# A change to a kernel

A Trainium2 kernel in Tile. Each change is traced through the code before it is run; then its result is given, and at the end why.

## The inputs

From the reference program:

~~~python
D_MODEL = 1024
BATCH = 1
SEQ = 1024
DEPTH = 1
CHUNK = 64
HEAD_DIM = 64
M_HEADS = 4
R_HEADS = 6
W_HEADS = 6
M_WIDTH = M_HEADS * HEAD_DIM
R_WIDTH = R_HEADS * HEAD_DIM
W_WIDTH = W_HEADS * HEAD_DIM
MIX_WIDTH = M_WIDTH + R_WIDTH + W_WIDTH
CONV_WIDTH = 4
W_LORA = 64
A_LORA = 64
G_LORA = 128
D_FF = -(-8 * D_MODEL // (3 * 256)) * 256
M_COLS = 4 * M_WIDTH + 2 * M_HEADS
R_COLS = 4 * R_WIDTH
W_COLS = 3 * W_WIDTH + W_LORA + A_LORA + G_LORA
P_COLS = M_COLS + R_COLS + W_COLS
RMS_EPS = 1e-6
HEAD_LN_EPS = 1e-5
RWKV_LN_EPS = 64e-5
ROPE_BASE = 10000.0
M_INIT = -1e30
kernel_name = "hybrid_mlstm_retention_rwkv7_trunk"
_first_inputs = setup_inputs
_narrow_inputs = setup_inputs
~~~

The reference program's inputs, by name, type and shape:

~~~text
x: float32 [1, 1024, 1024]
w_in: float32 [1, 1024, 3976]
ln1_g: float32 [1, 1024]
ln2_g: float32 [1, 1024]
lnf_g: float32 [1024]
m_conv: float32 [1, 4, 512]
m_b_i: float32 [1, 4]
m_b_f: float32 [1, 4]
m_ln_g: float32 [1, 256]
rw_mu: float32 [1, 1408]
rw_w0: float32 [1, 384]
rw_w_up: float32 [1, 64, 384]
rw_a0: float32 [1, 384]
rw_a_up: float32 [1, 64, 384]
rw_g_up: float32 [1, 128, 384]
rw_k_k: float32 [1, 384]
rw_k_a: float32 [1, 384]
rw_r_k: float32 [1, 384]
rw_ln_g: float32 [1, 384]
rw_ln_b: float32 [1, 384]
w_out: float32 [1, 1024, 1024]
w_gate: float32 [1, 1024, 2816]
w_up: float32 [1, 1024, 2816]
w_down: float32 [1, 2816, 1024]
~~~

## The kernel

This version passes the check below. Parts that the changes do not touch are left out, as marked.

~~~python
import math
from contextlib import ExitStack
from itertools import islice
import numpy as np
import concourse.bass as bass
import concourse.tile as tile
from concourse import mybir
from concourse._compat import with_exitstack
F32 = mybir.dt.float32
F32R = mybir.dt.float32r
AF = mybir.ActivationFunctionType
ALU = mybir.AluOpType
AX = mybir.AxisListType
PSUM = bass.MemoryType.PSUM
DRAM = bass.MemoryType.DRAM
P = 128
T = 1024
D = 1024
HF = 512
KT = 8
DH = 64
NC64 = 16
D_FF = 2816
FT = D_FF // P
EDEC = math.exp(-0.5)
M_INIT = -1e30
RMS_EPS = 1e-6
VEC = {}
# ... lines 29 to 35 left out
NVEC = _n
CST = {}
# ... lines 38 to 44 left out
NCST = _n
@with_exitstack
def trunk_kernel(ctx: ExitStack, tc: tile.TileContext, a: dict, out: bass.AP):
    nc = tc.nc
    V, S, G, PE, SY = nc.vector, nc.scalar, nc.gpsimd, nc.tensor, nc.sync
    const = ctx.enter_context(tc.tile_pool(name="const", bufs=1))
    act = ctx.enter_context(tc.tile_pool(name="act", bufs=4))
    dram = ctx.enter_context(tc.tile_pool(name="dram", bufs=1, space=DRAM))
    WRAW, WHL = 3, 4
    wp = ctx.enter_context(tc.tile_pool(name="wp", bufs=1))
    ev = ctx.enter_context(tc.tile_pool(name="ev", bufs=4))
    ps_a = ctx.enter_context(tc.tile_pool(name="ps_a", bufs=3, space=PSUM))
    ps_m = ctx.enter_context(tc.tile_pool(name="ps_m", bufs=3, space=PSUM))
    ps_c = ctx.enter_context(tc.tile_pool(name="ps_c", bufs=2, space=PSUM))
    def acc_tile():
        return ps_a.tile([P, HF], F32, name="acc", tag="acc")
    def misc_tile():
        return ps_m.tile([P, HF], F32, name="misc", tag="misc")
    def chain_tile():
        return ps_c.tile([P, HF], F32, name="chain", tag="chain")
    vec = const.tile([P, NVEC], F32, name="vec")
    SY.dma_start(out=vec, in_=a["vec"])
    def vc(name, i=0):
        lo = VEC[name][0] + i
        return vec[:, lo:lo + 1]
    def cc(name):
        lo, hi = CST[name]
        return cst[:, lo:hi]
    def split_hi(hi, src, scale=1.0):
        S.activation(hi, src, AF.Copy, scale=scale)
    def split_lo(lo, src, hi, eng=None):
        (eng or V).tensor_tensor(lo, src, hi.bitcast(F32), ALU.subtract)
    def w_tile(k, n, name, dtype, bufs):
        return wp.tile([P, 528], dtype, name=name, tag=name, bufs=bufs)[:, 0:k * n].rearrange("p (k c) -> p k c", k=k)
    def w_part(src):
        raw = w_tile(*src.shape[1:], "wraw", F32, WRAW)
        SY.dma_start(out=raw, in_=src)
        return raw
    def w_split(raw, eng=None):
        hi, lo = (w_tile(*raw.shape[1:], n, F32R, WHL) for n in ("whi", "wlo"))
        split_hi(hi, raw)
        split_lo(lo, raw, hi, eng)
        return [(hi[:, j, :], lo[:, j, :]) for j in range(hi.shape[1])]
    def split_parts(parts, eng=None):
        return [w for p in parts for w in w_split(p, eng)]
    def load_w(src, eng=None):
        return split_parts([w_part(src[:, k:k + 4]) for k in (0, 4)], eng)
    def three(ps, w, xh, xl, ks=range(KT)):
        for k in ks:
            hi, lo = w[k]
            PE.matmul(ps, lhsT=hi, rhs=xh[:, k, :], start=(k == 0), stop=False)
            PE.matmul(ps, lhsT=hi, rhs=xl[:, k, :], start=False, stop=False)
            PE.matmul(ps, lhsT=lo, rhs=xh[:, k, :], start=False, stop=(k == KT - 1))
    clock, events = [0.0], {}
    def signal(name, after=0.0):
        events[name] = clock[0] + after
    def weave(gens, sharing):
        live = [[0.0, None, g] for g in gens + sharing]
# ... lines 103 to 120 left out
    QUARTERS = (range(0, 2), range(2, 4), range(4, 6), range(6, 8))
    PART = 6 * 0.214
    def rms_stats(pool, acc, ntt, tag, dst):
        ps = misc_tile()
        for t in range(ntt):
            for j, s in enumerate(acc):
                PE.matmul(ps[:, t:t + 1], lhsT=s[:, t * P:(t + 1) * P], rhs=ones1, start=(j == 0), stop=(j == len(acc) - 1))
        ms = pool.tile([P, KT], F32, name="ms", tag=f"ms{tag}")
        V.tensor_scalar(ms[:, :ntt], ps[:, :ntt], 1.0 / D, RMS_EPS, ALU.mult, ALU.add)
        G.tensor_tensor(dst[:, :ntt], ms[:, :ntt], neghalf[:, :ntt], ALU.pow)
    def rms_expand(ps, rstd, t0, n):
        for t in range(n):
            PE.matmul(ps[:, t * P:(t + 1) * P], lhsT=rstd[:, t0 + t:t0 + t + 1].broadcast_to([P, P]),
                      rhs=ident, start=True, stop=True)
    two = (0, 1)
    ym_dram = [dram.tile([HF, 256], F32, name=f"ym_dram{h}", tag=f"ym_dram{h}") for h in two]
    yw_dram = [dram.tile([2, P, HF], F32, name=f"yw_dram{h}", tag=f"yw_dram{h}") for h in two]
    gate_dram = [dram.tile([6, P, HF], F32, name=f"gate_dram{h}", tag=f"gate_dram{h}") for h in two]
    add_dram = [dram.tile([3, P, HF], F32, name=f"add_dram{h}", tag=f"add_dram{h}") for h in two]
    mqk_dram = [dram.tile([4, P, HF], F32, name=f"mqk_dram{h}", tag=f"mqk_dram{h}") for h in two]
    v_dram = [dram.tile([HF, 2048], F32, name=f"v_dram{h}", tag=f"v_dram{h}") for h in two]
    GT = const.tile([P, 2, KT, 4], F32, name="GT")
    rstd = const.tile([P, KT], F32, name="rstd_x")
    rdec = const.tile([P, KT, 6], F32, name="rdec")
    rhalf = const.tile([P, KT], F32, name="rhalf")
    RS = const.tile([P, T], F32, name="RS")
    def rows_of(q):
        return slice(q * 64, (q + 1) * 64)
    big = ctx.enter_context(tc.tile_pool(name="big", bufs=2))
    ph1 = ctx.enter_context(ExitStack())
    sb = ph1.enter_context(tc.tile_pool(name="sb", bufs=1, reuse_waits="tile"))
    at = ph1.enter_context(tc.tile_pool(name="at", bufs=1, reuse_waits="tile"))
    NT = 9
    LAT = 0.93
    CHAIN, INV, ATT, NORM, MIX = 3.51, 20.16, 3.09, 3.26, 1.28
    def tmp(shape=None, name="t"):
        t = sb.tile([P, 520], F32, name=name, tag="t", bufs=NT)
        if shape is None:
            return t[:, 0:HF]
        n = int(np.prod(shape[1:]))
        v = t[:shape[0], 0:n]
        if len(shape) == 3:
            v = v.rearrange("p (a b) -> p a b", b=shape[2])
        return v
    def etmp(n=HF, name="e"):
        return ev.tile([P, 516], F32, name=name, tag="ev")[:, 0:n]
    xh, xl = zip(*([act.tile([P, KT, HF], F32R, name="act", tag="act") for _ in two] for _ in two))
    raw = [big.tile([P, KT, HF], F32, name="x_raw", tag="E") for _ in two]
    cst = const.tile([P, NCST], F32, name="cst")
    def load_x(h, k, n=2):
        SY.dma_start(out=raw[h][:, k:k + n], in_=a["xT"][:, k:k + n, h * HF:(h + 1) * HF])
    def w_cm(idx):
        return [w_part(a["w_cm"][idx][:, k:k + 4]) for k in (0, 4)]
# ... lines 174 to 181 left out
    first += [w_cm(2), [sb.tile([P, KT, P], F32, name="first_w", tag="kb")]]
# ... lines 183 to 186 left out
    neghalf = const.tile([P, 16], F32, name="neghalf")
    G.memset(neghalf, -0.5)
    ones1 = const.tile([P, 1], F32, name="ones1")
    S.activation(ones1, neghalf[:, 0:1], AF.Copy, scale=-2.0)
    omu = const.tile([P, 11], F32, name="omu")
    V.tensor_scalar(omu, vec[:, VEC["mu"][0]:VEC["mu"][1]], -1.0, 1.0, ALU.mult, ALU.add)
    hka = const.tile([P, 3], F32, name="hka")
    V.tensor_scalar(hka, vec[:, VEC["k_a"][0]:VEC["k_a"][1]], 0.5, None, ALU.mult)
    oka = const.tile([P, 3], F32, name="oka")
    V.tensor_scalar(oka, vec[:, VEC["k_a"][0]:VEC["k_a"][1]], -0.5, 1.0, ALU.mult, ALU.add)
    hw0 = const.tile([P, 3], F32, name="hw0")
    V.tensor_scalar(hw0, vec[:, VEC["w0"][0]:VEC["w0"][1]], 0.5, None, ALU.mult)
    ha0 = const.tile([P, 3], F32, name="ha0")
    V.tensor_scalar(ha0, vec[:, VEC["a0"][0]:VEC["a0"][1]], 0.5, None, ALU.mult)
    up = sb.tile([P, 384], F32, name="up", tag="up")
    SY.dma_start(out=up, in_=a["wa_up"])
    sums = [[tmp(name="sqa") for _ in two] for _ in two]
    def split_x(h, k):
        xt, hi = raw[h][:, k, :], xh[h][:, k, :]
        S.activation(hi, xt, AF.Copy, scale=vc("ln1_g", k))
        V.scalar_tensor_tensor(xl[h][:, k, :], in0=xt, scalar=vc("ln1_g", k), in1=hi.bitcast(F32),
                               op0=ALU.mult, op1=ALU.subtract)
    def square_x(h, k):
        xt, acc = raw[h][:, k, :], sums[h][k % 2]
        sq = tmp(name="sq") if k > 1 else acc
        S.activation(sq, xt, AF.Square)
        if k > 1:
            (V if k % 2 else G).tensor_tensor(acc, acc, sq, ALU.add)
    def x_steps():
        for k in range(KT):
            if k < 4:
                square_x(0, 2 * k)
                square_x(0, 2 * k + 1)
            split_x(1, k)
            if k > 3:
                square_x(1, k - 4)
            yield
        for k in range(4, KT):
            square_x(1, k)
            yield
    def scale_x():
        h = len(scaled)
        scaled.append(h)
        rms_stats(sb, sums[h], 4, "a", rstd[:, 4 * h:4 * h + 4])
        ps = misc_tile()
        rms_expand(ps, rstd, 4 * h, 4)
        S.copy(out=RS[:, h * HF:(h + 1) * HF], in_=ps)
        if h:
            G.tensor_scalar(rhalf, rstd, 0.5, None, ALU.mult)
            G.tensor_tensor(rdec, rstd.unsqueeze(2).broadcast_to([P, KT, 6]),
                            cc("kdec").unsqueeze(1).broadcast_to([P, KT, 6]), ALU.mult)
# ... lines 238 to 245 left out
    w_hi, w_lo = (sb.tile([P, KT, P], F32R, name="first_hl", tag="X", bufs=2) for _ in two)
# ... lines 247 to 249 left out
    def proj(*tiles, ws=None, between=iter(())):
        ws = ws or [load_w(a["w_cm"][idx], V) for idx, _ in tiles]
        for h in range(2):
            for (idx, done), w in zip(tiles, ws):
                ps = acc_tile()
                for ks in QUARTERS:
                    three(ps, w, xh[h], xl[h], ks)
                    next(between, None)
                    if ks.stop < KT:
                        yield PART, 0.0, True
                done(h, ps)
                yield (PART, 0.0, True) if h == 0 or w is not ws[-1] else (PART, 0.0)
    def evict(ps, h, dst):
        if h == len(scaled):
            scale_x()
        V.tensor_tensor(dst, ps, RS[:, h * HF:(h + 1) * HF], ALU.mult)
    carries = sb.tile([P, 11], F32, name="carry", tag="carry")
# ... lines 267 to 282 left out
    wa = []
    def take_wa(h, m):
        S.activation(m[0:64, :], m[0:64, :], AF.Tanh)
        wa.append(m)
    rkv = {}
    def rwkv_proj():
        rp = lambda: tmp((P, HF + 1), "rp")
        tiles = [shift_mix(0, rp, lambda: sb.tile([P, HF], F32, name="wa", tag="wa", bufs=2), take_wa)]
        for i in range(3):
            if i:
                yield f"taken{i - 1}"
            for n, j in (("r", 2), ("k", 5), ("v", 8)):
                def take(h, m, n=n, i=i):
                    rkv[n, i, h] = m
                    if n == "v":
                        signal(f"rkv{i}{h}", 1.5)
                tiles.append(shift_mix(j + i, rp, tmp, take))
            if i == 0:
                yield from proj(*tiles[:3], ws=first, between=x_steps())
# ... lines 302 to 307 left out
    def rwkv_prep():
        for i in range(3):
            for h in range(2):
                yield f"rkv{i}{h}"
                if i:
                    yield f"chain{i - 1}{h}"
                yield from rwkv_half(i, h, *(rkv[n, i, h] for n in "rkv"))
    def rwkv_half(i, h, r, k, v):
        ch = slice(i * P, (i + 1) * P)
        pa = misc_tile()
        PE.matmul(pa, lhsT=up[64:128, ch], rhs=wa[h][64:128, :], start=True, stop=True)
        th = tmp(name="th")
        S.activation(th, pa, AF.Tanh, scale=0.5, bias=ha0[:, i:i + 1])
        kk = tmp(name="kk")
        S.activation(kk, k, AF.Copy, scale=vc("k_k", i))
        t1 = tmp(name="t1")
        S.activation(t1, kk, AF.Square)
        pn = misc_tile()
        for t in range(4):
            PE.matmul(pn[:, 2 * t:2 * t + 2], lhsT=t1[:, t * P:(t + 1) * P], rhs=cc("ind"), start=True, stop=True)
        rn = sb.tile([P, 8], F32, name="rn", tag="rn")
        V.tensor_scalar(rn, pn[:, 0:8], 1e-24, None, ALU.max)
        G.tensor_tensor(rn, rn, neghalf[:, 0:8], ALU.pow)
        yield 0.9, 3.0
        S.activation(t1, th, AF.Identity, scale=hka[:, i:i + 1], bias=oka[:, i:i + 1])
        V.tensor_tensor(k, k, t1, ALU.mult)
        V.scalar_tensor_tensor(t1, in0=r, scalar=vc("r_k", i), in1=k, op0=ALU.mult, op1=ALU.mult)
        pb = misc_tile()
        PE.matmul(pb, lhsT=cc("bones"), rhs=t1, start=True, stop=True)
        V.tensor_tensor(t1, pb, v, ALU.mult)
        S.activation(t1, t1, AF.Identity, bias=vc("ln_b", i))
        SY.dma_start(out=add_dram[h][i], in_=t1)
        X = sb.tile([P, 8, 2, 64], F32, name="X", tag="X", bufs=2)
        pt = misc_tile()
        for t in range(4):
            PE.matmul(pt[:, t * P:(t + 1) * P], lhsT=v[:, t * P:(t + 1) * P], rhs=cc("center"), start=True, stop=True)
        p4 = pt.rearrange("p (t q d) -> p t q d", t=4, q=2)
        S.copy(out=X[64:128, 1::2, 0, :], in_=p4[64:128, :, 0, :])
        S.copy(out=X[0:64, 0::2, 1, :], in_=p4[0:64, :, 1, :])
        S.copy(out=X[64:128, 0::2, 0, :], in_=p4[0:64, :, 0, :])
        S.copy(out=X[0:64, 1::2, 1, :], in_=p4[64:128, :, 1, :])
        pw = misc_tile()
        PE.matmul(pw, lhsT=up[0:64, ch], rhs=wa[h][0:64, :], start=True, stop=True)
        cs = tmp(name="cs")
        S.activation(cs, pw, AF.Tanh, scale=0.5, bias=hw0[:, i:i + 1])
        V.tensor_scalar(cs, cs, 0.5, 0.5, ALU.mult, ALU.add)
        for z in (slice(z, z + P) for z in range(0, HF, P)):
            V.tensor_tensor_scan(cs[:, z], data0=cc("reset"), data1=cs[:, z], initial=0.0, op0=ALU.mult, op1=ALU.add)
        er = tmp((P, 8, 65), "er")
        G.memset(er[:, :, 0:1], 1.0)
        S.activation(er[:, :, 1:65], c3(cs), AF.Exp, scale=-EDEC)
        ek = cs
        S.activation(ek, cs, AF.Exp, scale=EDEC)
        if h:
            signal(f"taken{i}", 3.0)
        yield 2.6, 5.0
        pe = misc_tile()
        for t in range(4):
            for q in range(2):
                PE.matmul(pe[rows_of(q), t * P:(t + 1) * P],
                          lhsT=rn[:, 2 * t + q:2 * t + q + 1].broadcast_to([P, 64]), rhs=ident,
                          start=True, stop=True)
# ... lines 370 to 372 left out
        E = big.tile([P, 8, 2, 256], F32, name="E", tag="E")
        kb = sb.tile([P, 8, 2, 64], F32, name="kb", tag="kb")
        for q in range(2):
            rows = rows_of(q)
            V.tensor_tensor(kb[rows, :, q, :], c3(th)[rows], c3(ek)[rows], ALU.mult)
            V.tensor_tensor(kb[rows, :, 1 - q, :], c3(k)[rows], c3(ek)[rows], ALU.mult)
            V.tensor_tensor(E[rows, :, q, 128:192], c3(kk)[rows], er[rows, :, 0:64], ALU.mult)
            G.tensor_tensor(E[rows, :, q, 192:256], c3(r)[rows], er[rows, :, 1:65], ALU.mult)
        yield 0.9, 5.5
        for q in range(2):
            rows, orow = rows_of(q), rows_of(1 - q)
            for c0 in range(0, 8, 4):
                pgm = misc_tile()
                g4 = pgm.rearrange("p (c x) -> p c x", c=4)
                for c in range(4):
                    PE.matmul(g4[:, c, :], lhsT=kb[rows, c0 + c, :, :].rearrange("p a t -> p (a t)"),
                              rhs=E[rows, c0 + c, q, 128:256], start=True, stop=True)
                cs4 = slice(c0, c0 + 4)
                msk = cc("mask_k").unsqueeze(1).broadcast_to([P, 4, 64])
                V.tensor_tensor(E[orow, cs4, q, 192:256], g4[rows, :, 0:64], msk[rows], ALU.mult)
                V.tensor_tensor(E[orow, cs4, q, 128:192], g4[orow, :, 0:64], msk[orow], ALU.mult)
                V.tensor_tensor(E[:, cs4, q, 64:128], g4[:, :, 64:128],
                                cc("mask_r").unsqueeze(1).broadcast_to([P, 4, 64]), ALU.mult)
        dl = sb.tile([P, 8], F32, name="dl", tag="dl", bufs=3)
# ... lines 397 to 401 left out
        V.tensor_tensor(kb, kb, er[:, :, 64:65].unsqueeze(3).broadcast_to([P, 8, 2, 64]), ALU.mult)
        for c0 in range(0, 8, 4):
            pt = misc_tile()
            for c in range(4):
                PE.transpose(out=pt[:, c * P:(c + 1) * P], in_=kb[:, c0 + c, :, :].rearrange("p a t -> p (a t)"),
                             identity=ident)
            S.copy(out=E[:, c0:c0 + 4, :, 0:64], in_=pt.rearrange("p (c q d) -> p c q d", c=4, q=2))
        hv[i, h] = dict(E=E, X=X, dl=dl)
        signal(f"prep{i}{h}", 1.0)
# ... lines 411 to 414 left out
    def rwkv_inverse_issue(i, h, E):
        ab_d = dram.tile([2, 2, 8, 32, 32], F32, name="ab_d", tag=f"ab_d{i}{h}")
        for q in range(2):
            for b in range(2):
                SY.dma_start(out=ab_d[b, q].rearrange("c s t -> s c t"), in_=E[blk(q, b), :, q, col(b)])
        return ab_d
    def rwkv_inverse():
        for i in range(3):
            for h in range(2):
                yield f"ab{i}{h}"
                E, ab_d = hv_E[i, h]
                MN = sb.tile([P, 32, 32], F32, name="MN", tag="MN")
                R = sb.tile([P, 8, 32], F32, name="R", tag="R")
# ... lines 428 to 432 left out
                tv = ev.tile([P, 516], F32, name="rt", tag="ev")[:, 0:480].rearrange("p (s t) -> p s t", t=32)
                V.tensor_tensor(tv, mf[:, 34:34 + 15 * 66:66].unsqueeze(2).broadcast_to([P, 15, 32]), MN[:, 2:31:2], ALU.mult)
                V.tensor_tensor(MN[:, 1:30:2], MN[:, 1:30:2], tv, ALU.add)
                for u in range(1, 31, 2):
                    n, w = (u + 4) // 4, 31 - u
                    tv = sb.tile([P, 256], F32, name="rt", tag="tq", bufs=2)[:, 0:2 * n * w].rearrange("p (s j t) -> p s j t", j=2, t=w)
# ... lines 439 to 443 left out
                r_d = dram.tile([2, 2, 8, 32, 32], F32, name="r_d", tag=f"r_d{i}{h}")
# ... lines 445 to 448 left out
                T11, Q = (sb.tile([P, 8, 32], F32, name="tq", tag="tq", bufs=2) for _ in two)
# ... lines 450 to 471 left out
    def rwkv_chain():
        for i in range(3):
            yield from rwkv_chain_pair(i)
    def rwkv_chain_pair(i):
        st = None
        for h in range(2):
            yield f"inv{i}{h}"
            yield f"prep{i}{h}"
            E, X, dl = (hv[i, h][n] for n in ("E", "X", "dl"))
            for c in range(8):
                if c == 7 and h == 0:
                    yield f"prep{i}1"
                if c % 4 == 0:
                    if len(yws) > 1:
                        yield f"out{len(yws) - 2}"
                    yw = sb.tile([P, 4, 64], F32, name="yw", tag="yw", bufs=2)
                    var = sb.tile([P, 4], F32, name="yvar", tag="yvar", bufs=2)
                first, last = h == 0 and c == 0, h == 1 and c == 7
                if first:
                    st = sb.tile([P, 64], F32, name="st", tag="st", bufs=2)
                    G.memset(st, 0.0)
                    for q in range(2):
                        G.memset(X[rows_of(q), 0, q, :], 0.0)
                chn = chain_tile()
                pm = sb.tile([P, 64], F32, name="pm", tag="pm", bufs=2)
                for q in range(2):
                    PE.matmul(chn[rows_of(1 - q), 0:64], lhsT=E[:, c, q, 128:192], rhs=X[:, c, q, :],
                              start=True, stop=True)
                S.copy(out=pm, in_=chn[:, 0:64])
                yield 0.2, LAT
                for q in range(2):
                    PE.matmul(chn[rows_of(q), 64:128], lhsT=E[rows_of(1 - q), c, q, 192:256], rhs=pm[rows_of(1 - q), :],
                              start=True, stop=True)
                S.copy(out=X[0:64, c, 0, :], in_=chn[0:64, 64:128])
                S.copy(out=X[64:128, c, 1, :], in_=chn[64:128, 64:128])
                yield 0.2, LAT
                for q in range(2):
                    if not last:
                        PE.matmul(chn[rows_of(q), 128:192], lhsT=E[:, c, q, 0:64], rhs=X[:, c, q, :], start=True, stop=True)
                if not last:
                    nX, n = (X, c + 1) if c < 7 else (hv[i, 1]["X"], 0)
                    nst = sb.tile([P, 64], F32, name="st", tag="st", bufs=2)
                    for q in range(2):
                        d = rows_of(q)
                        V.scalar_tensor_tensor(nX[d, n, q, :], in0=st[d, :], scalar=dl[d, c:c + 1],
                                               in1=chn[d, 128:192], op0=ALU.mult, op1=ALU.add)
                        G.tensor_copy(nst[d, :], nX[d, n, q, :])
                for q in range(2):
                    d, o = rows_of(q), rows_of(1 - q)
                    PE.matmul(chn[o, 192:256], lhsT=E[:, c, q, 64:128], rhs=X[:, c, q, :], start=True, stop=False)
                    PE.matmul(chn[o, 192:256], lhsT=E[d, c, q, 192:256], rhs=st[d, :], start=False, stop=True)
                S.copy(out=yw[:, c % 4, :], in_=chn[:, 192:256])
                S.activation(sb.tile([P, 64], F32, name="ysq", tag="ysq"), chn[:, 192:256], AF.Square,
                             accum_out=var[:, c % 4:c % 4 + 1])
                if not last:
                    st = nst
                if c % 4 == 3:
                    norm_factor(yw, var, 4, 64e-5)
# ... lines 530 to 534 left out
    def rwkv_out():
        yield "gate"
        for i in range(3):
            for h in range(2):
                yield f"prep{i}{h}"
                for b in range(2):
                    n = 4 * i + 2 * h + b
                    sl = slice(b * 256, b * 256 + 256)
                    gate = lambda: sb.tile([P, 256], F32, name="gate", tag="gate", bufs=2)
# ... lines 544 to 571 left out
        def take(h, s):
            S.activation(s, s, AF.Tanh, scale=0.5)
            V.tensor_scalar(s, s, 0.5, 0.5, ALU.mult, ALU.add)
            for i in range(3):
                pg = misc_tile()
                PE.matmul(pg, lhsT=gup[:, i * P:(i + 1) * P], rhs=s, start=True, stop=True)
                for w in range(2):
                    g = etmp(name="g")
                    S.activation(g, pg, AF.Copy, scale=1.0 if w else vc("ln_g", i))
                    SY.dma_start(out=gate_dram[h][3 * w + i], in_=g)
# ... lines 582 to 584 left out
    def mlstm_proj(j):
        carry = sb.tile([P, 3], F32, name="carry3", tag="carry3", bufs=2)
# ... lines 587 to 606 left out
    def tok_proj(g, ts=range(KT)):
# ... lines 608 to 612 left out
        for part in [w_part(a[f"w_tm{g}"][:, k:k + 2]) for k in range(0, KT, 2)]:
            if nv:
                heads = part[:, :, 0:64 * nv].rearrange("p k (h d) -> p k h d", d=64)
                mean = sb.tile([P, 2, nv], F32, name="wmean", tag="wmean", bufs=2)
# ... lines 617 to 660 left out
    def a_tile(name, n=384, parts=P):
        return at.tile([P, 384], F32, name=name, tag="a", bufs=11)[0:parts, 0:n]
    rot = at.tile([P, KT, P], F32, name="rot", tag="rot")
    SY.dma_start(out=rot, in_=a["rot"])
    def mlstm_gates():
# ... lines 666 to 675 left out
        S.activation(t0, t0, AF.Ln, bias=1.0)
# ... lines 677 to 680 left out
        bl_d = dram.tile([2, 32], F32, name="bl_d", tag="bl_d")
        SY.dma_start(out=bl_d[0].unsqueeze(1), in_=t1[:, P - 1:P])
        SY.dma_start(out=bl_d[1].unsqueeze(1), in_=gf[:, P - 1:P])
        m2 = at.tile([4, 2, 8], F32, name="m2", tag="m2")
        for w in range(2):
            SY.dma_start(out=m2[:, w], in_=bl_d[w].rearrange("(c h) -> h c", h=4))
        mp = at.tile([4, 9], F32, name="mp4", tag="mp4")
        G.memset(mp[:, 0:1], M_INIT)
        V.tensor_tensor_scan(mp[:, 1:9], data0=m2[:, 0], data1=m2[:, 1], initial=M_INIT, op0=ALU.max, op1=ALU.add)
        mp_d = dram.tile([32], F32, name="mp_d", tag="mp_d")
        SY.dma_start(out=mp_d.rearrange("(c h) -> h c", h=4), in_=mp[:, 0:8])
        mpl = at.tile([32, 1], F32, name="mpl", tag="mpl")
        SY.dma_start(out=mpl, in_=mp_d.unsqueeze(1))
        V.tensor_scalar(t1, t1, mpl, None, ALU.max)
        ng = at.tile([32, 1], F32, name="ngl", tag="ngl")
        V.tensor_scalar(ng, t1[:, P - 1:P], -1.0, None, ALU.mult)
        g_d = dram.tile([32, P], F32, name="g_d", tag="g_d")
        SY.dma_start(out=g_d, in_=t1)
        V.tensor_tensor(gf, gf, t1, ALU.add)
        S.activation(gf, gf, AF.Exp, scale=-1.0)
        S.activation(gi, t1, AF.Exp, scale=-1.0, bias=mpl)
        S.activation(t0, gg, AF.Exp, bias=ng)
        V.tensor_scalar(t0, t0, 0.125, None, ALU.mult)
        dec = at.tile([32, 1], F32, name="dec", tag="dec")
        S.activation(dec, mpl, AF.Exp, bias=ng)
        d_d = dram.tile([32], F32, name="d_d", tag="d_d")
        SY.dma_start(out=d_d.unsqueeze(1), in_=dec)
        decr = at.tile([P, 8, 2], F32, name="decr", tag="decr")
# ... lines 709 to 711 left out
        tok = at.tile([P, 4, 8, 4], F32, name="gtok", tag="gtok")
# ... lines 713 to 715 left out
        S.copy(out=tok, in_=pt[:, 0:P].rearrange("p (w c h) -> p w c h", w=4, c=8))
        mg.update(g_d=g_d, decr=decr, gs=tok[:, 0], emr=tok[:, 1], iw=tok[:, 2], sw=tok[:, 3])
    CS, RR = {}, {}
    def head_norm(y, n, eps, sq, gate):
        S.activation(sq, y, AF.Square)
        var = sb.tile([P, 8], F32, name="var", tag="var", bufs=2)[:, 0:n]
        V.tensor_reduce(var, sq, AX.X, ALU.add)
        norm_factor(y, var, n, eps)
        G.tensor_tensor(y, y, gate, ALU.mult)
    def norm_factor(y, var, n, eps):
        V.tensor_scalar(var, var, 1.0 / 64, eps, ALU.mult, ALU.add)
        G.tensor_tensor(var, var, neghalf[:, 0:n], ALU.pow)
        G.tensor_tensor(y, y, var.unsqueeze(2).broadcast_to([P, n, 64]), ALU.mult)
    def chunk_of(c):
        return c // 4, slice((c % 4) * P, (c % 4) * P + P)
    def mlstm_load(c):
        h2, sl = chunk_of(c)
        qT, kT = (a_tile("mq", 256).rearrange("p (k t) -> p k t", k=2) for _ in two)
        for z, k0 in ((qT, 0), (kT, 2)):
            SY.dma_start(out=z, in_=mqk_dram[h2][k0:k0 + 2, :, sl].rearrange("k p t -> p k t"))
        MV = a_tile("MV", 260).rearrange("p (h d) -> p h d", h=4)
# ... lines 737 to 739 left out
        for q in range(2):
# ... lines 741 to 743 left out
            for p in range(2):
                hd = 2 * p + q
                S.activation(w[:, p, :], w[:, p, :], AF.Exp, scale=-1.0, bias=mg["gs"][:, c, hd:hd + 1])
            ws.append(w)
        return qT, kT, MV, ws
    def mlstm_chunk(c, qT, kT, MV, ws):
        h2, sl = chunk_of(c)
# ... lines 751 to 753 left out
        for q in range(2):
            rows = rows_of(q)
            pss = misc_tile()
            for p in range(2):
                PE.matmul(pss[:, p * P:(p + 1) * P], lhsT=kT[rows, p, :], rhs=qT[rows, p, :], start=True, stop=True)
            V.scalar_tensor_tensor(ws[q], in0=pss[:, 0:256].rearrange("p (a b) -> p a b", a=2), scalar=0.125, in1=ws[q],
                                   op0=ALU.mult, op1=ALU.mult)
            po = misc_tile()
            p4 = po[:, 0:260].rearrange("p (w a e) -> p w a e", w=2, a=2)
            for p in range(2):
                PE.matmul(p4[:, 0, p, :], lhsT=ws[q][:, p, :], rhs=MV[:, 2 * p + q, :], start=True, stop=True)
                if c:
                    PE.matmul(p4[:, 1, p, :], lhsT=qT[rows, p, :], rhs=CS["t"][rows, p, :], start=True, stop=True)
            dst = hh[:, q::2, :]
            if c:
                V.tensor_tensor(dst, p4[:, 1], mg["iw"][:, c, q::2].unsqueeze(2).broadcast_to([P, 2, 65]), ALU.mult)
                V.tensor_tensor(dst, dst, p4[:, 0], ALU.add)
            else:
                V.tensor_copy(dst, p4[:, 0])
        if c < KT - 1:
            pk = misc_tile()
            for p in range(2):
                PE.transpose(out=pk[:, p * P:(p + 1) * P], in_=kT[:, p, :], identity=ident)
            ks = a_tile("mks", 256).rearrange("p (h d) -> p h d", d=64)
            V.tensor_tensor(ks, pk[:, 0:256].rearrange("p (h d) -> p h d", d=64),
                            mg["sw"][:, c, :].unsqueeze(2).broadcast_to([P, 4, 64]), ALU.mult)
            pc = misc_tile()
            p3 = pc[:, 0:130].rearrange("p (a e) -> p a e", a=2)
            for p in range(2):
                for q in range(2):
                    PE.matmul(p3[rows_of(q), p, :], lhsT=ks[:, 2 * p + q, :], rhs=MV[:, 2 * p + q, :], start=True, stop=True)
            nw = at.tile([P, 2, 65], F32, name="CS", tag="CS", bufs=2)
            if c == 0:
                S.copy(out=nw, in_=p3)
            else:
                for p in range(2):
                    V.scalar_tensor_tensor(nw[:, p, :], in0=CS["t"][:, p, :], scalar=mg["decr"][:, c, p:p + 1],
                                           in1=p3[:, p, :], op0=ALU.mult, op1=ALU.add)
            CS["t"] = nw
        return hh, og
    def mlstm_finish(c, hh, og):
        h2, sl = chunk_of(c)
        y = hh[:, :, 0:64]
        dn = at.tile([P, 4], F32, name="dn", tag="dn", bufs=2)
        V.scalar_tensor_tensor(dn, in0=hh[:, :, 64], scalar=-1.0, in1=hh[:, :, 64], op0=ALU.mult, op1=ALU.max)
        V.tensor_tensor(dn, dn, mg["emr"][:, c, :], ALU.max)
        V.reciprocal(dn, dn)
        V.tensor_tensor(y, y, dn.unsqueeze(2).broadcast_to([P, 4, 64]), ALU.mult)
        head_norm(y, 4, 1e-5, a_tile("ysq", 256).rearrange("p (h d) -> p h d", d=64), og.rearrange("p (h d) -> p h d", d=64))
        SY.dma_start(out=ym_dram[h2][sl].rearrange("p (h d) -> p h d", d=64), in_=y)
    def ret_load(c):
        h2, sl = chunk_of(c)
        tiles = []
        for w in range(3):
            z = a_tile("rqkv"[0] + "qkv"[w])
            SY.dma_start(out=z, in_=v_dram[h2][sl, 512 + 384 * w:896 + 384 * w])
            tiles.append(z)
        return tiles
    def ret_chunk(c, qt, kt, RV):
        h2, sl = chunk_of(c)
        qkT = []
        for z in (qt, kt):
            pk = misc_tile()
            for p in range(3):
                PE.transpose(out=pk[:, p * P:(p + 1) * P], in_=z[:, p * P:(p + 1) * P], identity=ident)
            zT = a_tile("rT").rearrange("p (k t) -> p k t", k=3)
            S.copy(out=zT, in_=pk[:, 0:384].rearrange("p (k t) -> p k t", k=3))
            qkT.append(zT)
        qT, kT = qkT
        y = a_tile("ry").rearrange("p (h d) -> p h d", d=64)
        for q in range(2):
            rows = rows_of(q)
            pss = misc_tile()
            for p in range(3):
                PE.matmul(pss[:, p * P:(p + 1) * P], lhsT=kT[rows, p, :], rhs=qT[rows, p, :], start=True, stop=True)
            sw = a_tile("rsw").rearrange("p (a t) -> p a t", a=3)
            V.scalar_tensor_tensor(sw, in0=cc("causal").unsqueeze(1).broadcast_to([P, 3, P]), scalar=1.0,
                                   in1=pss[:, 0:384].rearrange("p (a j) -> p a j", a=3), op0=ALU.is_lt, op1=ALU.mult)
            po = misc_tile()
            p3 = po[:, 0:192].rearrange("p (a e) -> p a e", a=3)
            for p in range(3):
                hd = 2 * p + q
                PE.matmul(p3[:, p, :], lhsT=sw[:, p, :], rhs=RV[:, hd * 64:hd * 64 + 64], start=True, stop=(c == 0))
                if c:
                    PE.matmul(p3[:, p, :], lhsT=qT[rows, p, :], rhs=RR["t"][rows, p, :], start=False, stop=True)
            V.tensor_tensor(y[:, q::2, :], p3, cc("qdec")[:, q::2].unsqueeze(2).broadcast_to([P, 3, 64]), ALU.mult)
        if c < KT - 1:
            pr = misc_tile()
            p3 = pr[:, 0:192].rearrange("p (a e) -> p a e", a=3)
            for p in range(3):
                for q in range(2):
                    hd = slice((2 * p + q) * 64, (2 * p + q) * 64 + 64)
                    PE.matmul(p3[rows_of(q), p, :], lhsT=kt[:, hd], rhs=RV[:, hd], start=True, stop=True)
            nw = at.tile([P, 3, 64], F32, name="RR", tag="RR", bufs=2)
            if c:
                V.tensor_tensor(nw, p3, RR["t"], ALU.add)
                V.tensor_tensor(nw, nw, cc("cdec").unsqueeze(2).broadcast_to([P, 3, 64]), ALU.mult)
            else:
                V.tensor_tensor(nw, p3, cc("cdec").unsqueeze(2).broadcast_to([P, 3, 64]), ALU.mult)
            RR["t"] = nw
        return (y,)
    def ret_finish(c, y):
        h2, sl = chunk_of(c)
        rg = a_tile("rg").rearrange("p (h d) -> p h d", d=64)
        SY.dma_start(out=rg, in_=v_dram[h2][sl, 1664:2048].rearrange("p (h d) -> p h d", d=64))
        head_norm(y, 6, 1e-5, a_tile("ysq").rearrange("p (h d) -> p h d", d=64), rg)
    def ret_store(c, y):
        h2, sl = chunk_of(c)
        yh, yl = yT[h2]
        pt = misc_tile()
        for p in range(3):
            PE.transpose(out=pt[:, p * P:(p + 1) * P], in_=y[:, 2 * p:2 * p + 2, :].rearrange("p h d -> p (h d)"), identity=ident)
        p3 = pt[:, 0:384].rearrange("p (k t) -> p k t", k=3)
        split_hi(yh[:, 2:5, sl], p3)
        split_lo(yl[:, 2:5, sl], p3, yh[:, 2:5, sl])
    yT, x2, sqa2, h2h, h2l = [], [], [], [], []
    x2_dram = [dram.tile([KT, P, HF], F32, name=f"x2_dram{h}", tag=f"x2_dram{h}") for h in two]
# ... lines 871 to 898 left out
    def out_proj():
        nonlocal norm2
        for h in range(2):
            yield f"normed{h}"
            yh, yl = yT[h]
            x = big.tile([P, KT, HF], F32, name=f"x2_{h}", tag="E")
# ... lines 905 to 924 left out
    def second_norm(h, sqa):
        yield
        yield
        rs = const.tile([P, 4], F32, name=f"rs{h}", tag=f"rs{h}")
# ... lines 929 to 933 left out
        hh_ = act.tile([P, KT, HF], F32R, name="act", tag="act")
        hl_ = act.tile([P, KT, HF], F32R, name="act", tag="act")
# ... lines 936 to 944 left out
    def fillers():
# ... lines 946 to 954 left out
        for h in range(2):
# ... lines 956 to 959 left out
            yT.append([act.tile([P, KT, HF], F32R, name="act", tag="act") for _ in two])
# ... lines 961 to 992 left out
    with ExitStack() as ph3:
        sb = ph3.enter_context(tc.tile_pool(name="sb3", bufs=1, reuse_waits="tile"))
        act2 = ph3.enter_context(tc.tile_pool(name="act2", bufs=3, reuse_waits="tile"))
        NPRE, AHEAD = 2, 3
        op = {}
        def act2_tile():
            return act2.tile([P, KT, HF], F32R, name="act2", tag="act2")
        def token_operands():
# ... lines 1001 to 1004 left out
            rs = const.tile([P, 4], F32, name="rs1", tag="rs1")
# ... lines 1006 to 1010 left out
            hi1, lo1 = (act.tile([P, KT, HF], F32R, name="act", tag="act") for _ in two)
# ... lines 1012 to 1015 left out
            up4 = lambda s: slice(s.start + 4, s.stop + 4)
            def scale(ks):
                for k in range(ks.start, ks.stop):
                    V.scalar_tensor_tensor(z1[:, k, :], in0=z1[:, k, :], scalar=vc("ln2_g", k), in1=pr, op0=ALU.mult, op1=ALU.mult)
            def split(n, ks, src):
                hi, lo = op[n]
                split_hi(hi[:, ks, :], src)
                split_lo(lo[:, ks, :], src, hi[:, ks, :])
# ... lines 1024 to 1044 left out
        def product(ps, n, w, start, stop, between=iter(())):
            hi_x, lo_x = op[n]
            for k in range(4):
                hi, lo = w[k]
                PE.matmul(ps, lhsT=hi, rhs=hi_x[:, k, :], start=(start and k == 0), stop=False, skip_group_check=True)
                PE.matmul(ps, lhsT=hi, rhs=lo_x[:, k, :], start=False, stop=False, skip_group_check=True)
                PE.matmul(ps, lhsT=lo, rhs=hi_x[:, k, :], start=False, stop=(stop and k == 3), skip_group_check=True)
                if k % 2:
                    next(between, None)
        def store(h, f, t):
            SY.dma_start(out=a_dram[h][:, f, :], in_=t)
        a_dram = [dram.tile([P, FT, HF], F32, name=f"a_dram{h}", tag=f"a_dram{h}") for h in two]
# ... lines 1057 to 1060 left out
        for j in range(NPRE):
            ws = [load_w(raw[2 * j]) for raw in raws]
            ps = []
            for m in two:
                ps.append(acc_tile())
                product(ps[m], 1, ws[m][0:4], True, True, steps)
                pre[j, m] = sb.tile([P, HF], F32, name="pre", tag="pre", bufs=2 * NPRE)
# ... lines 1068 to 1076 left out
        def wino(j, m):
            raw = {}
            def load():
                r = sb.tile([P, 4, HF], F32, name="rg", tag="rg", bufs=2)
                for i in two:
                    SY.dma_start(out=r[:, 2 * i:2 * i + 2, :], in_=raws[m][2 * j + i].rearrange("p (z k) c -> p z (k c)", z=2))
                raw.update({11: r[:, 0, :], 12: r[:, 1, :], 21: r[:, 2, :], 22: r[:, 3, :]})
            def split(z):
                return w_split(z.rearrange("p (k c) -> p k c", k=4))
# ... lines 1086 to 1106 left out
            def finish(t, z, h, i):
                if m == 0:
                    S.activation(t, z, AF.Silu)
                else:
                    g = st["g", h, i]
                    (G if (h, i) == (1, 1) else V).tensor_tensor(g, g, z, ALU.mult)
                    store(h, 2 * j + i, g)
            def mult(n, w):
                if n == order[0]:
                    if m == 0:
                        st["work"] = big.tile([P, KT, HF], F32, name="work", tag="E")
# ... lines 1118 to 1159 left out
        GROUPS = (slice(0, 8), slice(8, 16), slice(16, FT))
        ah = {}
        def take(h, g):
            gs = GROUPS[g]
            new = act2_tile if g == 2 else (lambda: act.tile([P, KT, HF], F32R, name="act", tag="act"))
            hi, lo = new(), new()
            for f in range(gs.start, gs.stop, 4):
                n = min(4, gs.stop - f)
                r = sb.tile([P, 4, HF], F32, name="rg", tag="rg", bufs=2)
# ... lines 1169 to 1176 left out
        def final(h, sl, sqa):
            n = sl.stop - sl.start
            yield
            rs = sb.tile([P, 4], F32, name="rsc", tag="rsc", bufs=2)
# ... lines 1181 to 1185 left out
            for d in range(KT):
                o = wp.tile([P, 528], F32, name="o", tag=("whi", "wlo")[d % 2], bufs=WHL)[:, 0:n]
# ... lines 1188 to 1192 left out
        def down(h, d, sl):
            box = {}
            def mult(f0, w):
# ... lines 1196 to 1212 left out
                if d == 0:
                    sqa3[h] = sb.tile([P, HF], F32, name="sqa3", tag="pre", bufs=2 * NPRE)
# ... lines 1215 to 1239 left out
        for i in range(len(items) + AHEAD):
# ... lines 1241 to 1249 left out
            if i == last - 1:
                for h in two:
                    x3[h] = big.tile([P, KT, HF], F32, name="x3", tag="E")
                    SY.dma_start(out=x3[h], in_=x2_dram[h].rearrange("k p t -> p k t"))
        for _ in ends[0]:
# ... lines 1255 to 1258 left out
    def put(name, val):
        lo, hi = CST[name]
        c[:, lo:hi] = np.asarray(val, f).reshape(P, hi - lo)
# ... lines 1262 to 1280 left out
def _layout(inp):
# ... lines 1282 to 1285 left out
    def tiles(cols):
        return w[:, cols].reshape(KT, P, -1).transpose(1, 0, 2)
# ... lines 1288 to 1303 left out
    def put(name, val):
        lo, hi = VEC[name]
        vec[:, lo:hi] = val
# ... lines 1307 to 1316 left out
    vec[0:32, VEC["b_i"][0]] = np.tile(g["m_b_i"][0], 8)
    vec[0:32, VEC["b_f"][0]] = np.tile(g["m_b_f"][0], 8)
# ... lines 1319 to 1321 left out
def kernel(**inputs):
# ... lines 1323 to 1327 left out
    for name, v in ar.items():
        arrays[f"in_{name}"] = v
        aps[name] = nc.dram_tensor(f"in_{name}", v.shape, mybir.dt.from_np(v.dtype), kind="ExternalInput").ap()
    o = nc.dram_tensor("out_T", (D, T), F32, kind="ExternalOutput").ap()
# ... lines 1332 to 1336 left out
~~~

## The check

Each version is built for the chip and then run in the instruction-level simulator with its race detector on. The run must end, and the outputs must be finite and agree with the reference within bounds. A version can fail by a data race, a semaphore race, a deadlock, NaN or inf, wrong values, a read of memory that it has not written, or a refusal by the build. The simulator fills memory that was never written with NaN and refuses most reads of bytes that still belong to an earlier tile. Tile gives a tile its slot at its first write; tiles of one tag take their slots in the order in which the code first writes them, while other ready work may be reordered; a deadlock over slots is found when the kernel is built.

## Change 1, to the kernel above

~~~diff
--- before.py
+++ after.py
@@ -316,8 +316,12 @@
         ch = slice(i * P, (i + 1) * P)
         pa = misc_tile()
         PE.matmul(pa, lhsT=up[64:128, ch], rhs=wa[h][64:128, :], start=True, stop=True)
+        pw = misc_tile()
+        PE.matmul(pw, lhsT=up[0:64, ch], rhs=wa[h][0:64, :], start=True, stop=True)
         th = tmp(name="th")
         S.activation(th, pa, AF.Tanh, scale=0.5, bias=ha0[:, i:i + 1])
+        cs = tmp(name="cs")
+        S.activation(cs, pw, AF.Tanh, scale=0.5, bias=hw0[:, i:i + 1])
         kk = tmp(name="kk")
         S.activation(kk, k, AF.Copy, scale=vc("k_k", i))
         t1 = tmp(name="t1")
@@ -346,10 +350,6 @@
         S.copy(out=X[0:64, 0::2, 1, :], in_=p4[0:64, :, 1, :])
         S.copy(out=X[64:128, 0::2, 0, :], in_=p4[0:64, :, 0, :])
         S.copy(out=X[0:64, 1::2, 1, :], in_=p4[64:128, :, 1, :])
-        pw = misc_tile()
-        PE.matmul(pw, lhsT=up[0:64, ch], rhs=wa[h][0:64, :], start=True, stop=True)
-        cs = tmp(name="cs")
-        S.activation(cs, pw, AF.Tanh, scale=0.5, bias=hw0[:, i:i + 1])
         V.tensor_scalar(cs, cs, 0.5, 0.5, ALU.mult, ALU.add)
         for z in (slice(z, z + P) for z in range(0, HF, P)):
             V.tensor_tensor_scan(cs[:, z], data0=cc("reset"), data1=cs[:, z], initial=0.0, op0=ALU.mult, op1=ALU.add)
@@ -379,14 +379,15 @@
             V.tensor_tensor(E[rows, :, q, 128:192], c3(kk)[rows], er[rows, :, 0:64], ALU.mult)
             G.tensor_tensor(E[rows, :, q, 192:256], c3(r)[rows], er[rows, :, 1:65], ALU.mult)
         yield 0.9, 5.5
-        for q in range(2):
-            rows, orow = rows_of(q), rows_of(1 - q)
-            for c0 in range(0, 8, 4):
-                pgm = misc_tile()
-                g4 = pgm.rearrange("p (c x) -> p c x", c=4)
-                for c in range(4):
+        for c0 in range(0, 8, 4):
+            grams = [misc_tile().rearrange("p (c x) -> p c x", c=4) for _ in two]
+            for c in range(4):
+                for q, g4 in enumerate(grams):
+                    rows = rows_of(q)
                     PE.matmul(g4[:, c, :], lhsT=kb[rows, c0 + c, :, :].rearrange("p a t -> p (a t)"),
                               rhs=E[rows, c0 + c, q, 128:256], start=True, stop=True)
+            for q, g4 in enumerate(grams):
+                rows, orow = rows_of(q), rows_of(1 - q)
                 cs4 = slice(c0, c0 + 4)
                 msk = cc("mask_k").unsqueeze(1).broadcast_to([P, 4, 64])
                 V.tensor_tensor(E[orow, cs4, q, 192:256], g4[rows, :, 0:64], msk[rows], ALU.mult)
@@ -496,18 +497,26 @@
                 pm = sb.tile([P, 64], F32, name="pm", tag="pm", bufs=2)
                 for q in range(2):
                     PE.matmul(chn[rows_of(1 - q), 0:64], lhsT=E[:, c, q, 128:192], rhs=X[:, c, q, :],
-                              start=True, stop=True)
+                              start=True, stop=True, skip_group_check=True)
                 S.copy(out=pm, in_=chn[:, 0:64])
                 yield 0.2, LAT
                 for q in range(2):
                     PE.matmul(chn[rows_of(q), 64:128], lhsT=E[rows_of(1 - q), c, q, 192:256], rhs=pm[rows_of(1 - q), :],
-                              start=True, stop=True)
+                              start=False, stop=True, skip_group_check=True)
+                for q in range(2):
+                    d, o = rows_of(q), rows_of(1 - q)
+                    PE.matmul(chn[o, 192:256], lhsT=E[d, c, q, 192:256], rhs=st[d, :], start=False, stop=False,
+                              skip_group_check=True)
                 S.copy(out=X[0:64, c, 0, :], in_=chn[0:64, 64:128])
                 S.copy(out=X[64:128, c, 1, :], in_=chn[64:128, 64:128])
                 yield 0.2, LAT
                 for q in range(2):
                     if not last:
-                        PE.matmul(chn[rows_of(q), 128:192], lhsT=E[:, c, q, 0:64], rhs=X[:, c, q, :], start=True, stop=True)
+                        PE.matmul(chn[rows_of(q), 128:192], lhsT=E[:, c, q, 0:64], rhs=X[:, c, q, :], start=False, stop=True,
+                                  skip_group_check=True)
+                for q in range(2):
+                    PE.matmul(chn[rows_of(1 - q), 192:256], lhsT=E[:, c, q, 64:128], rhs=X[:, c, q, :], start=False, stop=True,
+                              skip_group_check=True)
                 if not last:
                     nX, n = (X, c + 1) if c < 7 else (hv[i, 1]["X"], 0)
                     nst = sb.tile([P, 64], F32, name="st", tag="st", bufs=2)
@@ -516,10 +525,6 @@
                         V.scalar_tensor_tensor(nX[d, n, q, :], in0=st[d, :], scalar=dl[d, c:c + 1],
                                                in1=chn[d, 128:192], op0=ALU.mult, op1=ALU.add)
                         G.tensor_copy(nst[d, :], nX[d, n, q, :])
-                for q in range(2):
-                    d, o = rows_of(q), rows_of(1 - q)
-                    PE.matmul(chn[o, 192:256], lhsT=E[:, c, q, 64:128], rhs=X[:, c, q, :], start=True, stop=False)
-                    PE.matmul(chn[o, 192:256], lhsT=E[d, c, q, 192:256], rhs=st[d, :], start=False, stop=True)
                 S.copy(out=yw[:, c % 4, :], in_=chn[:, 192:256])
                 S.activation(sb.tile([P, 64], F32, name="ysq", tag="ysq"), chn[:, 192:256], AF.Square,
                              accum_out=var[:, c % 4:c % 4 + 1])
@@ -751,19 +756,22 @@
         og = a_tile("og", 256)
         SY.dma_start(out=og, in_=v_dram[h2][sl, 256:512])
         hh = a_tile("hh", 260).rearrange("p (h d) -> p h d", h=4)
-        for q in range(2):
+        scores = [misc_tile() for _ in two]
+        for p in range(2):
+            for q, pss in enumerate(scores):
+                rows = rows_of(q)
+                PE.matmul(pss[:, p * P:(p + 1) * P], lhsT=kT[rows, p, :], rhs=qT[rows, p, :], start=True, stop=True)
+        for q, pss in enumerate(scores):
             rows = rows_of(q)
-            pss = misc_tile()
-            for p in range(2):
-                PE.matmul(pss[:, p * P:(p + 1) * P], lhsT=kT[rows, p, :], rhs=qT[rows, p, :], start=True, stop=True)
             V.scalar_tensor_tensor(ws[q], in0=pss[:, 0:256].rearrange("p (a b) -> p a b", a=2), scalar=0.125, in1=ws[q],
                                    op0=ALU.mult, op1=ALU.mult)
             po = misc_tile()
             p4 = po[:, 0:260].rearrange("p (w a e) -> p w a e", w=2, a=2)
+            if c:
+                for p in range(2):
+                    PE.matmul(p4[:, 1, p, :], lhsT=qT[rows, p, :], rhs=CS["t"][rows, p, :], start=True, stop=True)
             for p in range(2):
                 PE.matmul(p4[:, 0, p, :], lhsT=ws[q][:, p, :], rhs=MV[:, 2 * p + q, :], start=True, stop=True)
-                if c:
-                    PE.matmul(p4[:, 1, p, :], lhsT=qT[rows, p, :], rhs=CS["t"][rows, p, :], start=True, stop=True)
             dst = hh[:, q::2, :]
             if c:
                 V.tensor_tensor(dst, p4[:, 1], mg["iw"][:, c, q::2].unsqueeze(2).broadcast_to([P, 2, 65]), ALU.mult)
@@ -821,21 +829,26 @@
             qkT.append(zT)
         qT, kT = qkT
         y = a_tile("ry").rearrange("p (h d) -> p h d", d=64)
-        for q in range(2):
+        scores = [misc_tile() for _ in two]
+        for p in range(3):
+            for q, pss in enumerate(scores):
+                rows = rows_of(q)
+                PE.matmul(pss[:, p * P:(p + 1) * P], lhsT=kT[rows, p, :], rhs=qT[rows, p, :], start=True, stop=True)
+        for q, pss in enumerate(scores):
             rows = rows_of(q)
-            pss = misc_tile()
-            for p in range(3):
-                PE.matmul(pss[:, p * P:(p + 1) * P], lhsT=kT[rows, p, :], rhs=qT[rows, p, :], start=True, stop=True)
             sw = a_tile("rsw").rearrange("p (a t) -> p a t", a=3)
             V.scalar_tensor_tensor(sw, in0=cc("causal").unsqueeze(1).broadcast_to([P, 3, P]), scalar=1.0,
                                    in1=pss[:, 0:384].rearrange("p (a j) -> p a j", a=3), op0=ALU.is_lt, op1=ALU.mult)
             po = misc_tile()
             p3 = po[:, 0:192].rearrange("p (a e) -> p a e", a=3)
+            if c:
+                for p in range(3):
+                    PE.matmul(p3[:, p, :], lhsT=qT[rows, p, :], rhs=RR["t"][rows, p, :], start=(p == 0), stop=False,
+                              skip_group_check=True)
             for p in range(3):
                 hd = 2 * p + q
-                PE.matmul(p3[:, p, :], lhsT=sw[:, p, :], rhs=RV[:, hd * 64:hd * 64 + 64], start=True, stop=(c == 0))
-                if c:
-                    PE.matmul(p3[:, p, :], lhsT=qT[rows, p, :], rhs=RR["t"][rows, p, :], start=False, stop=True)
+                PE.matmul(p3[:, p, :], lhsT=sw[:, p, :], rhs=RV[:, hd * 64:hd * 64 + 64], start=(c == 0), stop=True,
+                          skip_group_check=True)
             V.tensor_tensor(y[:, q::2, :], p3, cc("qdec")[:, q::2].unsqueeze(2).broadcast_to([P, 3, 64]), ALU.mult)
         if c < KT - 1:
             pr = misc_tile()
~~~

### Trace

1. The hunks in order.
   - `rwkv_half` start: `pw` (tag "misc", PSUM) and `cs` (tag "t", 9 slots) move up, ahead of `kk` and `t1`, before `yield 0.9, 3.0`.
   - `rwkv_half` middle: the old place of `pw`/`cs` is removed.
   - `rwkv_half` grams: two misc banks per `c0`, matmuls interleaved over q.
   - `rwkv_chain_pair`: one `start=True` per half of `chn`, the rest `start=False`; the `st` product moves ahead of the X copies, and the E product ahead of the state update.
   - `mlstm_chunk`: two score banks, interleaved; the state product goes before the value product.
   - `ret_chunk`: the same, with the accumulation into `p3` turned round and `start=(p == 0)`.

2. Chain flags. Do later `start=False` products meet stale bits? With q=0 the first matmul writes partitions 64–127, cols 0:64; with q=1 it writes 0–63. The Trainium skill's PSUM page says `first_mm` clears bits over the whole 2 KiB bank on each quadrant written. All four quadrants are therefore clear outside 0:64. Cols 64:128 and 128:192 are each written once and overwrite. Cols 192:256 take the `st` product (overwrite, bits set), then the E product (add). For c=0, a middle c=4 and the last c=7 the pattern is the same; at `last` only 128:192 is dropped. Sums are unchanged.

3. Row tiles in `chn`. The `pm` product for q=0 uses rows 64–127 into partitions 0–63, and q=1 uses rows 0–63 into 64–127. The `st` product for q=0 uses rows 0–63 into 64–127, and q=1 uses 64–127 into 0–63. Each output half thus meets the same row tile in succession. The later E products use all 128 rows. No two concurrent half-array row tiles share a bank and quadrant here.

4. Moved reads in the chain. `st` for c=0 is the memset; later it is `nst` from `G.tensor_copy` in the previous trip. Both are traced before the moved matmul. The E product reads `X[:, c, q, :]` after the two `S.copy` lines into X. The ScalarE reads of `chn` lie in the bank that PE writes, and Tile orders same-bank pairs of engines. No missing writer is found.

5. Grams and scores. Row tiles 0 and 64 now alternate, but each q has its own misc tile, so its own bank. With 3 misc slots: mLSTM first-writes scores0, scores1, po0, po1; po1 takes the slot of scores0, whose last reader is the STT of q=0, already traced and independent of po1. Retention is the same. Grams take two, then two; the second pair needs slots whose readers are the earlier mask multiplies. The grams and the mLSTM scores drain without a later allocation.

6. Retention sum. For c=3: p=0 `start=True` clears the bank, p=1 and p=2 find clear bits and overwrite, and the `sw` products add. For c=0 each `sw` product has `start=True`, a single matmul per 64 columns; clearing bits leaves data. For c=7 the sum is as c=3. In mLSTM the two products go to different columns, each with start and stop. Values hold.

7. Tag "t" has `NT = 9` slots. What was live in `rwkv_half` before? Stage one first-writes th, kk, t1; then t1 goes to `add_dram` and v is last read by the "center" matmuls, and only then is cs first written, then er. With r, k, v that is 6 in stage one, and cs reuses freed space. After the change stage one first-writes th, cs, kk, t1: with r, k, v that is 7, before anything of this half is released.

8. Which other tiles of "t" can be live at that point? `rwkv_proj` makes r, k, v with `tmp` for h=0 and for h=1: six. For i of 1 or more it is released by `taken{i-1}`, signalled in stage two of half (i-1, 1). `rwkv_prep` does not start half (i, 0) until `chain{i-1}0`. So projections of both halves can be finished while prep waits for the chain.

9. Do both halves get finished in time? Figures from the constants in the yields, with rkv00 at 0: half (0,0) stages begin near 1.5, 5.4, 13, 19.4 and 26, ending near 28; the inverse (`INV` 20.16 and its other yields) ends near 61; eight chunks at 6.17 each (two `LAT`, `CHAIN` 3.51 and the small costs) bring chain00 to about 111. Half (0,1) follows half (0,0), so `taken0` comes near 35. Six projections of four `PART` (1.28 each) take about 31, so rkv11 is near 66. `weave` is left out, as is `shift_mix`, so the interleaving is an estimate; it says that r, k, v of both halves are live when half (1,0) begins.

10. Count for half (1,0). Before: 6 + th, kk, t1 = 9, exactly `NT`; then v and t1 go free, and cs and er fit. After: 6 + th, cs, kk = 9, and t1 is the tenth.

11. Can a slot free up without t1? k is last read after `k = k * t1`; r is read by the STT writing t1 and later by E; v is read by `t1 = pb * v`, all behind t1. th is read into t1 and again in kb. kk is squared into t1 and read in E. cs is scanned and becomes `ek`, read in kb, which needs the new k. The three tiles of h=1 are used only by half (1,1), whose own th, in the tag's order, comes after this t1. Every release lies behind the first write of t1: a cycle. Reordering ready work cannot help, because first writes in one tag keep code order.

12. Check of i=0: r and k of both halves plus v of h=0 make 5, as `proj(*tiles[:3])` precedes v; with th, cs, kk, t1 the count is 9 and fits. The pressure comes at i=1 or i=2. `pa` and `pw` take two of three misc slots and are drained by two Tanh reads; however, cs's read of `pw` needs only the seventh-to-eighth slot, so no extra cycle there.

13. Weighing: PSUM flags, row tiles and moved reads hold. The one fault is cs taken ahead of t1 in a tag whose nine slots were just filled, which should show when the kernel is built, as a slot deadlock. The remaining doubt is the left-out `weave` schedule, which could trace half (1,0) before v of h=1 exists. The forecast is a deadlock.

Verdict before the run: it deadlocks (chance of passing: 35 in 100).

### Result

The version deadlocked.

~~~text
DeadlockException: Deadlock detected!
Tile gate_2241 (needed by I-2243, InstDMACopy from kernel.py::550) is waiting for a slot of tag 'gate' (without tag= or offset=, a tile's tag is its name) of pool 'sb' (bufs=2); all of that tag's slots are held by gate_1841, gate_1846.
Tile t1_2201 (needed by I-2202, InstActivation from kernel.py::328) is waiting for a slot of tag 't' of pool 'sb' (bufs=9); all of that tag's slots are held by cs_2197, kk_2199, t_1327, t_1397, t_1477, t_1594, t_1649, t_1697, th_2195.
Tile whi_2938 (needed by I-2940, InstActivation from kernel.py::74) is waiting for a slot of tag 'whi' (without tag= or offset=, a tile's tag is its name) of pool 'wp' (bufs=4); all of that tag's slots are held by whi_2449, whi_2453, whi_2457, whi_2461.
Tile wraw_2936 (needed by I-2937, InstDMACopy from kernel.py::81) is waiting for a slot of tag 'wraw' (without tag= or offset=, a tile's tag is its name) of pool 'wp' (bufs=3); all of that tag's slots are held by wraw_2930, wraw_2932, wraw_2934.
Tile yw_2684 (needed by I-2798, InstTensorCopy from kernel.py::528) is waiting for a slot of tag 'yw' (without tag= or offset=, a tile's tag is its name) of pool 'sb' (bufs=2); all of that tag's slots are held by yw_1773, yw_2158.
Tile acc_2889 (needed by I-2890, InstMatmult from kernel.py::631) is waiting for a slot of tag 'acc' (without tag= or offset=, a tile's tag is its name) of pool 'ps_a' (bufs=3); all of that tag's slots are held by acc_2754, acc_2820, acc_2849.
Tile chain_2986 (needed by I-2988, InstMatmult from kernel.py::499) is waiting for a slot of tag 'chain' (without tag= or offset=, a tile's tag is its name) of pool 'ps_c' (bufs=2); all of that tag's slots are held by chain_2686, chain_2862.
If the tiles on a line above must be live at the same time, raise bufs= for their tag or give some of them another tag.
  line 1345, in kernel: with tile.TileContext(nc) as tc:
~~~

## Trying a fix

Steps 10 and 11 found it: t1_2201 waits on tag 't' while six t_ tiles, th_2195, cs_2197 and kk_2199 hold all 9 slots. The repair keeps the early `pw` product but drains it into this half's idle `kb` tile, leaving cs at its old place.

~~~diff
--- before.py
+++ after.py
@@ -321,6 +321,7 @@
         th = tmp(name="th")
         S.activation(th, pa, AF.Tanh, scale=0.5, bias=ha0[:, i:i + 1])
-        cs = tmp(name="cs")
-        S.activation(cs, pw, AF.Tanh, scale=0.5, bias=hw0[:, i:i + 1])
+        kb = sb.tile([P, 8, 2, 64], F32, name="kb", tag="kb")
+        tw = kb.rearrange("p c a t -> p (c a t)")[:, 0:HF]
+        S.activation(tw, pw, AF.Tanh, scale=0.5, bias=hw0[:, i:i + 1])
         kk = tmp(name="kk")
         S.activation(kk, k, AF.Copy, scale=vc("k_k", i))
@@ -351,5 +352,6 @@
         S.copy(out=X[64:128, 0::2, 0, :], in_=p4[0:64, :, 0, :])
         S.copy(out=X[0:64, 1::2, 1, :], in_=p4[64:128, :, 1, :])
-        V.tensor_scalar(cs, cs, 0.5, 0.5, ALU.mult, ALU.add)
+        cs = tmp(name="cs")
+        V.tensor_scalar(cs, tw, 0.5, 0.5, ALU.mult, ALU.add)
         for z in (slice(z, z + P) for z in range(0, HF, P)):
             V.tensor_tensor_scan(cs[:, z], data0=cc("reset"), data1=cs[:, z], initial=0.0, op0=ALU.mult, op1=ALU.add)
@@ -372,5 +374,4 @@
         V.tensor_tensor(th, th, kk, ALU.mult)
         E = big.tile([P, 8, 2, 256], F32, name="E", tag="E")
-        kb = sb.tile([P, 8, 2, 64], F32, name="kb", tag="kb")
         for q in range(2):
             rows = rows_of(q)
~~~

Half (1,0) again needs 6 + th, kk, t1 = 9 slots before cs. No buffer is added. The one slot of `kb` is now claimed earlier, but its previous holder ends with transposes traced before this half, so no cycle arises there. The scaled Tanh is read into cs before `kb` receives its products. What remains is a left-out line that uses tag `kb`, or a second fault in the PSUM hunks; both look unlikely. Chance of passing: 87 in 100.

The patched version passed the check.

The run confirms that the build finds slots for every tile and that the outputs agree; it was not run on a chip. The patch cures the fault and gives up some freedom: the Tanh of `pw` now waits for the `kb` slot. "its previous holder ends with transposes" is false for half (0,0), where `first_w` holds it. No printed place needs the same mend.

## Why change 1 failed

The rule comes from how Tile gives slots: first writes within one tag keep the code's order, so a tile that needs a slot cannot wait on releases lying behind its own first write. Before the change these lines were protected by place: `cs` was first written after the last reads of v and after `t1` had gone to `add_dram`, so two slots of tag `t` could come free for `cs` and `er`.

On a chip. The build stops while the instructions are being ordered, so no program exists and nothing reaches a chip.

The trace in hindsight. The cause was reached. Step 10 decided it, and step 11 showed that no slot frees without `t1`.

The count in step 10 and the cycle in step 11, on which the verdict rests, hold. Step 4's "`st` for c=0 is the memset" holds only for h=0, since `first` asks for `h == 0 and c == 0`; for h=1 it is the carried `nst`, and the step's conclusion stands. Step 9's times, and with them the choice of i=1 in step 10, rested on the left-out `weave` and `shift_mix`. Its estimate was that both halves' tiles are live, and six tiles named `t` among the holders agree with it. The message does not print i.

The patched version keeps the early `pw`, the reordered grams, the chain flags and the score changes, so the closings of steps 2 to 6 agree with a run that passed. Step 12's on `pw` concerns the early read by `cs`, which in the patched version goes into `kb` instead; it agrees with the message, which lists no tile of tag `misc`.

To carry over. When a tile's first write is moved earlier within a tag of fixed slots, count the live tiles at that point, including those another generator has already filled for the next half. Then check whether any slot can be released before the next first write in that tag.
